# Two-layer transformer with sparse and latent attention, gated merge, and MLP

A Trainium2 kernel in raw Bass, and a series of changes to it. Each change is traced through the code, then its result is given.

The kernel runs two layers over 512 tokens of width 1024, kept transposed in `x`, and applies a final norm. The Sync queue streams weight slabs into the two halves of `stage`; the Scalar and Vector engines split each slab into a high and a low part in `wsplit`, and `three` multiplies the parts on the Tensor engine into PSUM banks. Vector, Scalar and Pool between them evacuate, rotate, scale and split the projections into views of `area` that different phases reuse, and the gates pass through `gates_dram`. Most hand-offs are counted semaphores whose thresholds grow with the layer index `l`; `s_const` counts the five initial loads and `s_init` the four initial on-chip writes.

## The inputs

The reference program's inputs, by name, type and shape:

~~~text
x: float32 [1, 512, 1024]
attn_norm: float32 [2, 1024]
w_in: float32 [2, 1024, 3768]
cmp_pe: float32 [2, 2, 32, 64]
cmp_w1: float32 [2, 2, 2048, 256]
cmp_w2: float32 [2, 2, 256, 64]
nsa_w_o: float32 [2, 512, 1024]
mla_q_norm: float32 [2, 256]
mla_kv_norm: float32 [2, 128]
mla_w_uq: float32 [2, 256, 768]
mla_w_ukv: float32 [2, 128, 1024]
mla_w_o: float32 [2, 512, 1024]
w_out: float32 [2, 1024, 1024]
mlp_norm: float32 [2, 1024]
w_up: float32 [2, 1024, 4096]
w_down: float32 [2, 4096, 1024]
final_norm: float32 [1024]
~~~

## The kernel

This version passes the check below. Parts that the changes do not touch are left out, as marked.

~~~python
from contextlib import ExitStack
import concourse.bass as bass
from concourse import mybir
F32 = mybir.dt.float32
R32 = mybir.dt.float32r
BF16 = mybir.dt.bfloat16
ACT = mybir.ActivationFunctionType
ALU = mybir.AluOpType
AX = mybir.AxisListType
P = 128
L = 2
S = 512
D = 1024
KT = D // P
QT = S // P
HD = 64
HEADS = 8
PAIRS = HEADS // 2
N_CMP = 31
NC = 32
EPS = 1e-6
TINY = 1e-30
NSA_SCALE = HD ** -0.5
MLA_SCALE = 96 ** -0.5
U_Q, U_KS, U_KW, U_V, U_KC, U_VC, U_MISC, U_CQ, U_CKV = 0, 4, 5, 6, 8, 9, 10, 11, 13
U_GATE, U_W1, U_W2K, U_W2V, U_MLA, U_WO, U_OUT, U_MLP = 14, 30, 38, 39, 40, 44, 52, 60
QUARTERS = 4
U_QUARTER = 2 * KT
NU = U_MLP + QUARTERS * U_QUARTER
G_Q, G_KS, G_KW, G_KC, G_VC, G_MISC, G_CQ, G_CKV = 0, 4, 5, 6, 7, 8, 9, 11
G_GATE, G_MLA, G_OUT, G_MLP = 12, 28, 44, 52
NG = G_MLP + QUARTERS * U_QUARTER
ROPE_TILES = [0, 1, 2, 3, G_KS, G_KW, G_KC]
WUSED0 = 2
GFREE0 = KT + 2
PR_ATTN, PR_MLP, PR_QN, PR_KVN, PR_PE, NPAR = 0, 8, 16, 18, 19, 51
NSA_JOBS = [(t, e, br, qt) for t in range(PAIRS) for e in range(2) for br in range(2) for qt in range(QT)]
MLA_JOBS = [(t, e, 0, qt) for t in range(PAIRS) for e in range(2) for qt in range(QT)]
NJ = len(NSA_JOBS) + len(MLA_JOBS)
NSA_PASSES = len(NSA_JOBS) // QT
NHP = NJ // QT
PT_STEP = 384
PT_LEN = 3 * PT_STEP + S
LAG_SCALE, LAG_T, LAG_LO, LAG_PV, LAG_OHI, LAG_OLO = 1, 2, 3, 4, 5, 6
AREA = 13312
class Chain:
    def __init__(self, eng, sem):
        self.eng, self.sem, self.n = eng, sem, 0
    def restart(self):
        self.eng.sem_clear(self.sem)
        self.n = 0
    def mark(self, ins):
        ins.then_inc(self.sem, 1)
        self.n += 1
    def wait(self):
        self.eng.wait_ge(self.sem, self.n)
def build(nc, units, params, x_in, tables, cf32, cmasks, gates_dram, out):
    ctx = ExitStack()
    with ctx:
        def sb(name, shape, dt):
            return ctx.enter_context(nc.sbuf_tensor(name, shape, dt))
        def bank(name):
            return ctx.enter_context(nc.psum_tensor(name, [P, 512], F32))
        def sem(name):
            return ctx.enter_context(nc.semaphore(name))
        x = sb("x", [P, KT, S], F32)
        stage = sb("stage", [P, 2, 1024], F32)
        wsplit = sb("wsplit", [P, 2, 2, 1024], R32)
        xg = sb("xg", [P, 2, KT, S], R32)
        area = sb("area", [P, AREA], R32)
        area_b = sb("area_b", [P, 2 * 2 * PT_LEN], R32)
        pcT = sb("pcT", [P, 2, 2, S], R32)
        cn = sb("cn", [P, 2, 3, S], R32)
        vblk = sb("vblk", [P, 2, 4, P], R32)
        F = sb("F", [P, 8, S], F32)
        Y = sb("Y", [P, 2, S], F32)
        rs = sb("rs", [P, S], F32)
        kpe = sb("kpe", [P, S], F32)
        rope = sb("rope", [P, 3, S], F32)
        constf = sb("constf", [P, 2, P], F32)
        constb = sb("constb", [P, 3, P], BF16)
        ones = sb("ones", [P, P], F32)
        par_all = sb("par_all", [P, L * NPAR + KT], F32)
        par = sb("par", [P, NPAR], F32)
        rc = sb("rc", [P, 3, QT], F32)
        gt = sb("gt", [P, QT, 24], F32)
        small = sb("small", [P, 4, 17], F32)
# ... lines 88 to 90 left out
        QS = area[:, 0:4096].rearrange("p (h n) -> p h n", h=HEADS)
        KN = area[:, 4096:8192].rearrange("p (b g c n) -> p b g c n", b=2, g=2, c=2)
        VN = area[:, 8192:13312].rearrange("p (c b t n) -> p c b t n", c=2, b=2, t=QT)
        MQ = area[:, 0:4096].rearrange("p (s e c n) -> p s e c n", s=2, e=2, c=2)
        MK = area[:, 4096:8192].rearrange("p (s e c n) -> p s e c n", s=2, e=2, c=2)
        MV = area[:, 8192:11264].rearrange("p (s c t n) -> p s c t n", s=2, c=2, t=QT)
        H = area[:, 0:8192].rearrange("p (c m n) -> p c m n", c=2, m=KT)
        PT = area_b[:, :].rearrange("p (s c n) -> p s c n", s=2, c=2)
        TB = area_b[:, 0:4096].rearrange("p (k c j n) -> p k c j n", k=2, c=2, j=16)
        HK = area_b[:, 4096:4352].rearrange("p (c j n) -> p c j n", c=2, j=2)
        kcmp = area_b[:, S + PT_STEP:S + PT_STEP + 4 * NC].rearrange("p (c n) -> p c n", c=2)
        HV = area_b[:, 4352:5376].rearrange("p (c j g n) -> p c j g n", c=2, j=2, g=2)
        ident, mask01 = constf[:, 0, :], constf[:, 1, :].rearrange("p (q n) -> p q n", q=QT)
        identb, causal = constb[:, 0, :], constb[:, 1, :]
        cmask = constb[:, 2, :].rearrange("p (q n) -> p q n", q=QT)
        cosN, sinN, tabM = rope[:, 0, :], rope[:, 1, :], rope[:, 2, :]
        G = [bank("G0"), bank("G1")]
        SB = [bank("S0"), bank("S1")]
        TP = [bank("T0"), bank("T1")]
        O = [bank("O0"), bank("O1")]
        def sems(*names):
            return [sem(n) for n in names]
        eps = small[:, 0, 16:17]
        tbf = F[:, 0:2, :].rearrange("p a n -> p (a n)")
        final = [F[:, 4, :], F[:, 5, :], F[:, 6, :], F[:, 7, :], F[:, 0, :], F[:, 1, :], Y[:, 0, :], Y[:, 1, :]]
        def pt_view(slot, c, qt):
            if qt < 3:
                t = PT[:, slot, c, 0:QT * PT_STEP].rearrange("p (k n) -> p k n", n=PT_STEP)
                return t[:, 0:qt + 1, qt * P:(qt + 1) * P]
            t = PT[:, slot, c, P:P + QT * PT_STEP].rearrange("p (k n) -> p k n", n=PT_STEP)
            return t[:, 0:QT, 2 * P:3 * P]
        def tp_view(i, qt):
            return TP[i][:, 0:(qt + 1) * P].rearrange("p (k n) -> p k n", n=P)
        def pair_ends(n, j):
            return j + 1 == len(n) or n[j + 1][0] != n[j][0]
        s_const, s_init = sems("s_const", "s_init")
        s_w = sems("s_w0", "s_w1")
        s_whi, s_wlo = sems("s_whi", "s_wlo")
# ... lines 129 to 133 left out
        s_xhi, s_xlo = sems("s_xhi", "s_xlo")
        s_rot, s_roped = sems("s_rot", "s_roped")
        s_rhi, s_rlo, s_kl = sems("s_rhi", "s_rlo", "s_kl")
        s_vz, s_vhi, s_vlo = sems("s_vz", "s_vhi", "s_vlo")
# ... lines 138 to 151 left out
        s_pv = sem("s_pv")
        s_ohi, s_olo = sems("s_ohi", "s_olo")
        s_mready, s_mhi, s_mlo = sems("s_mready", "s_mhi", "s_mlo")
        s_mab, s_mg, s_mghi, s_mglo = sems("s_mab", "s_mg", "s_mghi", "s_mglo")
        s_hsq, s_hhi, s_hlo = sems("s_hsq", "s_hhi", "s_hlo")
        s_fin, s_out = sems("s_fin", "s_out")
        s_stand = sem("s_stand")
        s_dvec = sem("s_dvec")
        block = ctx.enter_context(nc.Block())
        @block.sync
        def _(sp):
            sp.dma_start(stage[:, 0, :], units[0]).then_inc(s_w[0], 16)
            sp.dma_start(stage[:, 1, :], units[1]).then_inc(s_w[1], 16)
            with sp.Fori(1, L * NU // 2 + 1) as i:
                for s in range(2):
                    sp.wait_ge(s_wlo, i * 2 + (s - 1))
                    sp.dma_start(stage[:, s, :], units[bass.ds(i * 2 + s, 1)].rearrange("o p n -> (o p) n"))\
                        .then_inc(s_w[s], 16)
            for m in range(KT):
                sp.wait_ge(s_fin, m + 1)
                sp.dma_start(out[m], final[m]).then_inc(s_out, 16)
            sp.wait_ge(s_w[0], 16 * (L * NU // 2 + 1))
            sp.wait_ge(s_w[1], 16 * (L * NU // 2 + 1))
            sp.wait_ge(s_out, 16 * KT)
        @block.gpsimd
        def _(pool):
            pool.dma_start(x[:, :, :], x_in).then_inc(s_const, 16)
            pool.dma_start(par_all[:, :], params).then_inc(s_const, 16)
            pool.dma_start(rope[:, :, :], tables).then_inc(s_const, 16)
            pool.dma_start(constf[:, :, :], cf32).then_inc(s_const, 16)
            pool.dma_start(F[:, 4, 0:3 * P].rearrange("p (c n) -> p c n", c=3), cmasks).then_inc(s_const, 16)
            pool.memset(ones[:, :], 1.0).then_inc(s_init, 1)
            pool.memset(vblk[:, :, :, :].bitcast(F32), 0.0).then_inc(s_init, 1)
            pool.wait_ge(s_const, 80)
            with pool.Fori(0, L) as l:
                pool.wait_ge(s_par, l + 1)
                pool.sem_inc(s_stand, 1)
                for c in range(2):
                    for br in range(2):
                        zeros = VN[:, c, br, :, :].rearrange("p t (z n) -> p t z n", n=HD)
                        ins = pool.memset(zeros[:, :, 0:5:2, :].bitcast(F32), 0.0)
                ins.then_inc(s_vz, 1)
                for r, g in enumerate(ROPE_TILES):
                    pool.wait_ge(s_gfree, l * NG + (g + 1 + GFREE0))
                    if r >= 2:
                        pool.wait_ge(s_roped, l * 7 + (r - 1))
                    if r == 0:
                        pool.wait_ge(s_vz, l * 2 + 1)
                    elif ROPE_TILES[r - 1] in (G_KS, G_KW):
                        pool.wait_ge(s_kl, l * 2 + (ROPE_TILES[r - 1] - G_KS + 1))
                    for q in range(4):
                        o = q ^ 1
                        ins = pool.tensor_tensor(F[32 * q:32 * q + 32, r % 2, :], Y[32 * o:32 * o + 32, g % 2, :],
                                                 sinN[32 * o:32 * o + 32, :], ALU.mult)
                    ins.then_inc(s_rot, 1)
                    if g in (G_KS, G_KW):
                        br = g - G_KS
                        pool.wait_ge(s_rot, l * 7 + (r + 1))
                        pool.wait_ge(s_rhi, l * 6 + (r + 1))
                        for gr in range(2):
                            src = F[64 * gr:64 * gr + 64, 3 + r % 2, :]
                            for half in range(2):
                                ins = pool.tensor_tensor(KN[64 * half:64 * half + 64, br, gr, 1, :], src,
                                                         KN[64 * gr:64 * gr + 64, br, gr, 0, :], ALU.subtract)
                        ins.then_inc(s_kl, 1)
                for i in range(2 * KT):
                    pool.wait_ge(s_ty, l * 16 + (i + 1))
                    pool.sem_inc(s_stand, 1)
                    pool.dma_start(gates_dram[i], Y[:, i % 2, :]).then_inc(s_gst[i % 2], 16)
                pool.wait_ge(s_rot, l * 7 + 7)
                pool.wait_ge(s_pv, l * NHP + NSA_PASSES)
                pool.sem_inc(s_stand, 1)
                for s in range(2):
                    for c in range(2):
                        ins = pool.memset(MV[:, s, c, :, HD:2 * HD].bitcast(F32), 0.0)
                ins.then_inc(s_vz, 1)
                pool.wait_ge(s_gst[0], l * 128 + 128)
                pool.wait_ge(s_gst[1], l * 128 + 128)
                for m in range(KT):
                    if m < 2:
                        pool.wait_ge(s_plo, l * NJ + NJ)
                    else:
                        pool.wait_ge(s_mab, l * KT + (m - 1))
                    pool.sem_inc(s_stand, 1)
                    pool.dma_start(F[:, m % 2, :], gates_dram[m]).then_inc(s_gld[m % 2], 16)
                    pool.dma_start(F[:, 2 + m % 2, :], gates_dram[KT + m]).then_inc(s_gld[m % 2], 16)
                with pool.Fori(0, QUARTERS) as f:
                    for m in range(KT):
                        pool.wait_ge(s_gfree, l * NG + f * U_QUARTER + (G_MLP + m + 1 + GFREE0))
                        if m >= 2:
                            pool.wait_ge(s_hlo, l * (QUARTERS * KT) + f * KT + (m - 1))
                        pool.tensor_tensor(F[:, m % 2, :], Y[:, m % 2, :], Y[:, m % 2, :], ALU.mult)\
                            .then_inc(s_hsq, 1)
        @block.scalar
        def _(act):
            def split_hi(half, u):
                s = u % 2
                act.wait_ge(s_w[s], half * 16 + (u // 2 + 1) * 16)
                act.wait_ge(s_wused, half * 2 + (u + 1))
                act.activation(wsplit[:, s, 0, :], stage[:, s, :], ACT.Copy).then_inc(s_whi, 1)
            def squares(n, x_ready, gains):
                for m in range(KT):
                    act.wait_ge(s_gfree, x_ready + m)
                    if m >= 2:
                        act.wait_ge(s_sqadd, n * KT + (m - 1))
                    act.activation(F[:, m % 2, :], x[:, m, :], ACT.Square).then_inc(s_sq, 1)
                    if gains is not None:
                        act.activation(xg[:, 0, m, :], x[:, m, :], ACT.Copy, scale=par[:, gains + m:gains + m + 1])\
                            .then_inc(s_xhi, 1)
            def root(n, columns):
                act.wait_ge(s_ms, n + 1)
                if columns:
                    act.activation(rc[:, 2, :], TP[0][:, 0:QT], ACT.Sqrt, scale=1.0 / D, bias=eps)
                act.activation(F[:, 3, :], SB[0][:, :], ACT.Sqrt, scale=1.0 / D, bias=eps).then_inc(s_rms, 1)
# ... lines 266 to 276 left out
                        act.wait_ge(s_trans, l * NJ + (job0 + j + 1))
                        if hp >= 2:
                            act.wait_ge(s_pv, l * NHP + (hp - 1))
                        act.activation(pt_view(hp % 2, 0, n[j][3]), tp_view(j % 2, n[j][3]), ACT.Copy)\
                            .then_inc(s_phi, 1)
                    j = i - LAG_OHI
                    if 0 <= j < len(n) and pair_ends(n, j):
                        pc = start_pair + n[j][0]
                        act.wait_ge(s_pv, l * NHP + ((job0 + j) // QT + 1))
                        act.activation(xg[:, 0, pc, :], O[pc % 2][:, :], ACT.Copy).then_inc(s_ohi, 1)
            def mla_proj(l, p):
                s, g, hi0 = p % 2, G_MLA + 4 * p, 4 * p + 1
                split_hi(l * (NU // 2), U_MLA + p + 1)
                if p >= 2:
                    act.wait_ge(s_pv, l * NHP + (NSA_PASSES + 2 * (p - 1)))
                for e in range(2):
                    act.wait_ge(s_gfree, l * NG + (g + e + 1 + GFREE0))
                    act.activation(MQ[:, s, e, 0, :], Y[:, e, :], ACT.Copy, scale=MLA_SCALE).then_inc(s_mhi, 1)
                act.wait_ge(s_mready, l * 12 + (3 * p + 3))
                for e in range(2):
                    ins = act.activation(MK[0:64, s, e, 0, :], G[0][64 * e:64 * e + 64, :], ACT.Copy)
                ins.then_inc(s_mhi, 1)
                act.wait_ge(s_wused, l * NU + (U_MLA + p + 1 + WUSED0))
                src = G[1][:, :].rearrange("p (t e n) -> p t e n", t=QT, e=2)
                dst = MV[:, s, 0, :, :].rearrange("p t (z n) -> p t z n", n=HD)
                act.activation(dst[:, :, 0:3:2, :], src, ACT.Copy).then_inc(s_mhi, 1)
            def gate_tanh(l, i):
                act.wait_ge(s_gfree, l * NG + (G_GATE + i + 1 + GFREE0))
                act.activation(Y[:, i % 2, :], Y[:, i % 2, :], ACT.Tanh, scale=0.5).then_inc(s_ty, 1)
            act.wait_ge(s_const, 80)
            act.wait_ge(s_init, 4)
            split_hi(0, 0)
            with act.Fori(0, L) as l:
                half = l * (NU // 2)
                def ahead(u):
                    split_hi(half, u + 1)
                act.wait_ge(s_par, l + 1)
                squares(l * 2, l * NG + (GFREE0 - KT + 1), PR_ATTN)
                ahead(0)
                root(l * 2, True)
                for r in range(4):
                    if r > 0:
                        ahead(r)
                    act.wait_ge(s_roped, l * 7 + (r + 1))
                    q = F[:, 3 + r % 2, :]
                    act.activation(QS[0:64, 2 * r, :], q[0:64], ACT.Copy, scale=NSA_SCALE)
                    act.activation(QS[64:128, 2 * r + 1, :], q[64:128], ACT.Copy, scale=NSA_SCALE).then_inc(s_rhi, 1)
                for br in range(2):
                    ahead(U_KS + br)
                    act.wait_ge(s_roped, l * 7 + (5 + br))
                    for gr in range(2):
                        k = F[64 * gr:64 * gr + 64, 3 + br, :]
                        for hf in range(2):
                            ins = act.activation(KN[64 * hf:64 * hf + 64, br, gr, 0, :], k, ACT.Copy)
                    ins.then_inc(s_rhi, 1)
                ahead(U_V)
                ahead(U_V + 1)
                act.wait_ge(s_rs, l * 2 + 1)
                act.wait_ge(s_wused, l * NU + (U_V + 2 + WUSED0))
                for tt in range(QT):
                    src = SB[tt // 2][:, 256 * (tt % 2):256 * (tt % 2) + 256].rearrange("p (b g n) -> p b g n", b=2, g=2)
# ... lines 338 to 444 left out
        def _(dve):
            chain = Chain(dve, s_dvec)
            def split_lo(half, u):
                s = u % 2
                dve.wait_ge(s_whi, half * 2 + (u + 1))
                dve.tensor_tensor(wsplit[:, s, 1, :], stage[:, s, :], wsplit[:, s, 0, :], ALU.subtract)\
                    .then_inc(s_wlo, 1)
            def rest(out_ap, full, scale, hi):
                return dve.scalar_tensor_tensor(out_ap, full, scale, hi, ALU.mult, ALU.subtract)
            def norm_sum(n, gains):
                for m in range(KT):
                    dve.wait_ge(s_sq, n * KT + (m + 1))
                    if m == 0:
                        dve.tensor_copy(F[:, 2, :], F[:, 0, :]).then_inc(s_sqadd, 1)
                    else:
                        dve.wait_ge(s_sqadd, n * KT + m)
                        dve.tensor_tensor(F[:, 2, :], F[:, 2, :], F[:, m % 2, :], ALU.add).then_inc(s_sqadd, 1)
                    if gains is not None:
                        dve.wait_ge(s_xhi, n * KT + (m + 1))
                        rest(xg[:, 1, m, :], x[:, m, :], par[:, gains + m:gains + m + 1], xg[:, 0, m, :])\
                            .then_inc(s_xlo, 1)
            def norm_end(n, columns):
                dve.wait_ge(s_rms, n + 1)
                if columns:
                    chain.mark(dve.reciprocal(rc[:, 0, :], rc[:, 2, :]))
                    chain.wait()
                    dve.tensor_scalar(rc[:, 1, :], rc[:, 0, :], 0.5, None, ALU.mult)
                dve.reciprocal(rs[:, :], F[:, 3, :]).then_inc(s_rs, 1)
                dve.wait_ge(s_const, 80)
                dve.wait_ge(s_rs, n + 1)
            def jobs(l, job0, n, start_pair, gated, hook):
# ... lines 476 to 497 left out
                        dve.tensor_tensor(pt_view(hp % 2, 1, n[j][3]), tp_view(j % 2, n[j][3]),
                                          pt_view(hp % 2, 0, n[j][3]), ALU.subtract).then_inc(s_plo, 1)
                    j = i - LAG_OLO
                    if 0 <= j < len(n) and pair_ends(n, j):
                        pc = start_pair + n[j][0]
                        dve.wait_ge(s_ohi, l * 8 + (pc + 1))
                        dve.tensor_tensor(xg[:, 1, pc, :], O[pc % 2][:, :], xg[:, 0, pc, :], ALU.subtract)\
                            .then_inc(s_olo, 1)
            def mla_proj(l, p):
                s, g, hi0 = p % 2, G_MLA + 4 * p, 4 * p + 1
                split_lo(l * (NU // 2), U_MLA + p + 1)
                for e in range(2):
                    dve.wait_ge(s_mready, l * 12 + (3 * p + e + 1))
                    dve.tensor_tensor(Y[:, e, :], G[e][:, :], tabM, ALU.mult).then_inc(s_gfree, 1)
                for e in range(2):
                    dve.wait_ge(s_mhi, l * 17 + (hi0 + e + 1))
                    rest(MQ[:, s, e, 1, :], Y[:, e, :], MLA_SCALE, MQ[:, s, e, 0, :]).then_inc(s_mlo, 1)
                dve.wait_ge(s_mhi, l * 17 + (hi0 + 3))
                for e in range(2):
                    ins = dve.tensor_tensor(MK[0:64, s, e, 1, :], G[0][64 * e:64 * e + 64, :], MK[0:64, s, e, 0, :],
                                            ALU.subtract)
                ins.then_inc(s_gfree, 1)
                dve.wait_ge(s_mhi, l * 17 + (hi0 + 4))
                src = G[1][:, :].rearrange("p (t e n) -> p t e n", t=QT, e=2)
                hi = MV[:, s, 0, :, :].rearrange("p t (z n) -> p t z n", n=HD)
                lo = MV[:, s, 1, :, :].rearrange("p t (z n) -> p t z n", n=HD)
                dve.tensor_tensor(lo[:, :, 0:3:2, :], src, hi[:, :, 0:3:2, :], ALU.subtract).then_inc(s_gfree, 1)
            dve.sem_inc(s_gfree, GFREE0)
            dve.memset(eps, EPS).then_inc(s_init, 1)
            dve.wait_ge(s_const, 80)
            dve.tensor_copy(constb[:, :, :].rearrange("p c n -> p (c n)"), F[:, 4, 0:3 * P]).then_inc(s_init, 1)
            split_lo(0, 0)
            with dve.Fori(0, L) as l:
                half = l * (NU // 2)
                def ahead(u):
                    split_lo(half, u + 1)
                def evac(g, u, dst):
                    dve.wait_ge(s_wused, l * NU + (u + 1 + WUSED0))
                    dve.tensor_tensor(dst, G[g % 2][:, :], rs[:, :], ALU.mult).then_inc(s_gfree, 1)
                def own(g):
                    dve.wait_ge(s_gfree, l * NG + (g + 1 + GFREE0))
                def q_lo(r):
                    dve.wait_ge(s_rhi, l * 6 + (r + 1))
                    q = F[:, 3 + r % 2, :]
                    rest(QS[64:128, 2 * r, :], q[0:64], NSA_SCALE, QS[0:64, 2 * r, :])
                    rest(QS[0:64, 2 * r + 1, :], q[64:128], NSA_SCALE, QS[64:128, 2 * r + 1, :]).then_inc(s_rlo, 1)
                def rotate(r, g, u, between=None):
                    evac(g, u, Y[:, g % 2, :])
                    own(g)
                    chain.mark(dve.tensor_tensor(F[:, 2, :], Y[:, g % 2, :], cosN, ALU.mult))
                    if between is not None:
                        between()
                    dve.wait_ge(s_rot, l * 7 + (r + 1))
                    chain.wait()
                    dve.tensor_tensor(F[:, 3 + r % 2, :], F[:, 2, :], F[:, r % 2, :], ALU.add).then_inc(s_roped, 1)
                chain.restart()
                dve.tensor_copy(par[:, :], par_all[:, bass.ds(l * NPAR, NPAR)]).then_inc(s_par, 1)
                dve.wait_ge(s_par, l + 1)
                norm_sum(l * 2, PR_ATTN)
                ahead(0)
                norm_end(l * 2, True)
# ... lines 559 to 703 left out
                def merged_lo(m):
                    dve.wait_ge(s_mghi, l * KT + (m + 1))
                    rest(H[:, 1, m, :], F[:, 6 + m % 2, :], 0.5, H[:, 0, m, :]).then_inc(s_mglo, 1)
# ... lines 707 to 740 left out
                                .then_inc(s_hlo, 1)
            dve.wait_ge(s_gfree, L * NG + GFREE0)
            norm_sum(L * 2, None)
            norm_end(L * 2, False)
            for m in range(KT):
                dve.scalar_tensor_tensor(final[m], x[:, m, :], par_all[:, L * NPAR + m:L * NPAR + m + 1], rs[:, :],
                                         ALU.mult, ALU.mult).then_inc(s_fin, 1)
        @block.tensor
        def _(pe):
            def three(dst, a, b, first, last, check=False):
                pe.matmul(dst, a(0), b(0), start=first, stop=False, skip_group_check=check)
                pe.matmul(dst, a(0), b(1), start=False, stop=False, skip_group_check=check)
                return pe.matmul(dst, a(1), b(0), start=False, stop=last, skip_group_check=check)
            def wtile(u, k, width=P):
                return lambda c: wsplit[:, u % 2, c, k * width:(k + 1) * width]
            def rows(t, k):
                return lambda c: t[:, c, k, :]
            def tile(dst, u, t, first=None):
                for k in range(KT):
                    if first is not None:
                        first(k)
                    ins = three(dst, wtile(u, k), rows(t, k), k == 0, k == KT - 1)
                ins.then_inc(s_wused, 1)
            def mean_square(n, columns):
                pe.wait_ge(s_sqadd, n * KT + KT)
                if columns:
                    for tt in range(QT):
                        pe.matmul(TP[0][:, tt:tt + 1], F[:, 2, tt * P:(tt + 1) * P], ones[:, 0:1], start=True, stop=True)
                pe.matmul(SB[0][:, :], ones[:, :], F[:, 2, :], start=True, stop=True).then_inc(s_ms, 1)
            pe.sem_inc(s_wused, WUSED0)
            pe.wait_ge(s_init, 4)
            pe.wait_ge(s_const, 80)
            with pe.Fori(0, L) as l:
                def unit(u):
                    pe.wait_ge(s_wlo, l * NU + (u + 1))
                def free(g):
                    pe.wait_ge(s_gfree, l * NG + (g + 1 + GFREE0 - 2))
                def project(g, u, first=None):
                    unit(u)
                    free(g)
                    tile(G[g % 2][:, :], u, xg, first)
                project(0, 0, lambda k: pe.wait_ge(s_xlo, l * 16 + (k + 1)))
                mean_square(l * 2, True)
                for g in range(1, 6):
                    project(g, g)
                pe.wait_ge(s_rms, l * 2 + 1)
                for hf in range(2):
                    unit(U_V + hf)
                    for tt in range(QT):
                        dst = SB[tt // 2][:, 256 * (tt % 2):256 * (tt % 2) + 256]
                        for k in range(4):
                            ins = three(dst, lambda c: xg[:, c, 4 * hf + k, tt * P:(tt + 1) * P], wtile(U_V + hf, k, 256),
                                        hf == 0 and k == 0 and tt % 2 == 0, hf == 1 and k == 3, True)
                    ins.then_inc(s_wused, 1)
                project(G_KC, U_KC)
                project(G_VC, U_VC)
                unit(U_MISC)
                for tt in range(QT):
                    for k in range(KT):
                        three(TP[1][:, 24 * tt:24 * tt + 24], lambda c: xg[:, c, k, tt * P:(tt + 1) * P],
                              lambda c: wsplit[:, U_MISC % 2, c, k * P:k * P + 24], k == 0, k == KT - 1)
# ... lines 802 to 812 left out
                def hidden_T(kind):
                    pe.wait_ge(s_const, 80)
                    pe.wait_ge(s_hs, l * 2 + (kind + 1))
                    for c in range(2):
                        ins = pe.transpose(TP[kind][:, 64 * c:64 * c + 64], F[0:64, 2 + kind, P * c:P * c + P],
                                           ident[0:64, 0:64])
                    ins.then_inc(s_hT, 1)
# ... lines 820 to 864 left out
                def nsa_scores(i):
                    t, e, br, qt = NSA_JOBS[i]
                    w = (qt + 1) * P
                    for c in range(2):
                        pe.matmul(SB[i % 2][:, 0:w], QS[:, 2 * t + e, qt * P:w], KN[:, br, t // 2, c, 0:w],
                                  start=(c == 0), stop=False)
                def mla_scores(i):
                    t, e, _, qt = MLA_JOBS[i]
                    w = (qt + 1) * P
                    if qt == 0:
                        pe.wait_ge(s_mlo, l * 9 + (2 + 2 * t + e))
                        pe.wait_ge(s_gfree, l * NG + (G_MLA + 4 * t + 4 + GFREE0))
                    three(SB[i % 2][:, 0:w], lambda c: MQ[:, t % 2, e, c, qt * P:w], lambda c: MK[:, t % 2, e, c, 0:w],
                          True, False)
                def nsa_values(hp):
                    t, e, br, _ = NSA_JOBS[hp * QT]
                    dst = O[t % 2]
                    if e == 0 and br == 0:
                        if t >= 2:
                            pe.wait_ge(s_olo, l * 8 + (t - 1))
                        three(dst[:, :], lambda c: vblk[:, c, t, :], lambda c: pcT[:, t // 2, c, :], True, False)
                    col = 128 * (t // 2) + (64 if e == 0 else 0)
                    return dst, lambda kt: (lambda c: VN[:, c, br, kt, col:col + P]), False, e == 1 and br == 1
                def mla_values(hp):
                    t, e, _, _ = MLA_JOBS[hp * QT]
                    if e == 0:
                        pe.wait_ge(s_olo, l * 8 + (PAIRS + t - 1))
                    return O[t % 2], lambda kt: (lambda c: MV[:, t % 2, c, kt, 64 * e:64 * e + P]), e == 0, e == 1
                def jobs(job0, n, scores, values, hook):
                    for i in range(len(n) + LAG_PV + 1):
# ... lines 895 to 973 left out
def _columns(w, cols):
    import numpy as np
    w = w[:, cols]
    return np.ascontiguousarray(w.reshape(-1, P, w.shape[1]).transpose(1, 0, 2)).reshape(P, -1)
def _units(w):
    import numpy as np
    r = np.arange
    slabs = np.zeros((L * NU + 2, P, 1024), np.float32)
    for l in range(L):
        n = l * NU
        wi, w1, w2 = w["w_in"][l], w["cmp_w1"][l], w["cmp_w2"][l]
        def put(u, slab):
            slabs[n + u, :, :slab.shape[1]] = slab
        for t in range(4):
            put(U_Q + t, _columns(wi, r(128 * t, 128 * t + 128)))
        put(U_KS, _columns(wi, r(768, 896)))
        put(U_KW, _columns(wi, r(1024, 1152)))
        v = _columns(wi, np.concatenate([r(896, 1024), r(1152, 1280)]))
        put(U_V, v[:, 0:1024])
        put(U_V + 1, v[:, 1024:2048])
        put(U_KC, _columns(wi, r(512, 640)))
        put(U_VC, _columns(wi, r(640, 768)))
        put(U_MISC, _columns(wi, np.concatenate([r(1280, 1304), r(1264, 1304), r(1688, 1720), r(1704, 1720), r(1688, 1704)])))
        for t in range(2):
            put(U_CQ + t, _columns(wi, r(1304 + 128 * t, 1432 + 128 * t)))
        put(U_CKV, _columns(wi, r(1560, 1688)))
        for i in range(2 * KT):
            put(U_GATE + i, _columns(wi, r(1720 + 128 * i, 1848 + 128 * i)))
        for kind in range(2):
            slab = _columns(w1[kind], r(256))
            for i in range(4):
                put(U_W1 + 4 * kind + i, slab[:, 1024 * i:1024 * i + 1024])
        put(U_W2K, _columns(w2[0], np.concatenate([r(64), r(64)])))
        put(U_W2V, _columns(w2[1], r(64)))
        for p in range(PAIRS):
            head = np.concatenate([r(96), r(80, 96), r(64, 80)])
            uq = _columns(w["mla_w_uq"][l], np.concatenate([192 * p + head, 192 * p + 96 + head]))
            kv = [256 * p + 128 * e + o + r(64) for o in (0, 64) for e in range(2)]
            put(U_MLA + p, np.concatenate([uq, _columns(w["mla_w_ukv"][l], np.concatenate(kv))], axis=1))
        for m in range(KT):
            c = r(128 * m, 128 * m + 128)
            put(U_WO + m, np.concatenate([_columns(w["nsa_w_o"][l], c), _columns(w["mla_w_o"][l], c)], axis=1))
            put(U_OUT + m, _columns(w["w_out"][l], c))
            for f in range(QUARTERS):
                put(U_MLP + f * U_QUARTER + m, _columns(w["w_up"][l], D * f + c))
                put(U_MLP + f * U_QUARTER + KT + m, _columns(w["w_down"][l][D * f:D * f + D], c))
    return slabs
def _params(w):
    import numpy as np
    cols = []
    for l in range(L):
        for name in ("attn_norm", "mlp_norm", "mla_q_norm", "mla_kv_norm"):
            cols.append(w[name][l].reshape(-1, P).T)
        for kind in range(2):
            cols.append(w["cmp_pe"][l, kind].reshape(16, P).T)
    cols.append(w["final_norm"].reshape(-1, P).T)
    return np.ascontiguousarray(np.concatenate(cols, axis=1))
def _constants():
    import numpy as np
    def angles(d):
        inv = np.float32(10000.0) ** (-np.arange(0, d, 2, dtype=np.float32) / np.float32(d))
        a = np.arange(S, dtype=np.float32)[None, :] * inv.astype(np.float32)[:, None]
        return np.cos(a).astype(np.float32), np.sin(a).astype(np.float32)
    c, s = angles(64)
    cm, sm = angles(32)
    tables = np.stack([np.concatenate([c, c, c, c]), np.concatenate([s, -s, s, -s]),
                       np.concatenate([np.ones((64, S), np.float32), cm, cm, -sm, sm])], axis=1)
    q = np.arange(P)
    seen = (16 * np.arange(NC) + 31)[None, None, :] <= (P * np.arange(QT)[None, :, None] + q[:, None, None])
    seen &= (np.arange(NC) < N_CMP)[None, None, :]
    eye = np.eye(P, dtype=np.float32)
    cf = np.stack([eye, seen.reshape(P, P).astype(np.float32)], axis=1)
    neg = np.float32(-1e30)
    cb = np.stack([eye, np.where(q[None, :] <= q[:, None], 0, neg), np.where(seen.reshape(P, P), 0, neg)], axis=1)
    return np.ascontiguousarray(tables.astype(np.float32)), cf, np.ascontiguousarray(cb.astype(np.float32))
def kernel(**inputs):
    import numpy as np
    import concourse.bacc as bacc
    from concourse import mybir as mb
    from concourse.bass_utils import run_bass_kernel_spmd as run
    w = {k: np.asarray(v) for k, v in inputs.items()}
    tables, cf, cb = _constants()
    arrays = {
        "units": _units(w), "params": _params(w), "tables": tables, "cf32": cf, "cmasks": cb,
        "x_in": np.ascontiguousarray(w["x"][0].T.reshape(KT, P, S).transpose(1, 0, 2)),
    }
    nc = bacc.Bacc("TRN2", target_bir_lowering=False, num_devices=1)
    ins = {k: nc.dram_tensor(k, v.shape, mb.dt.from_np(v.dtype), kind="ExternalInput").ap() for k, v in arrays.items()}
    gates = nc.dram_tensor("gates", (2 * KT, P, S), mb.dt.float32, kind="Internal").ap()
    out = nc.dram_tensor("out", (KT, P, S), mb.dt.float32, kind="ExternalOutput").ap()
    build(nc, ins["units"], ins["params"], ins["x_in"], ins["tables"], ins["cf32"], ins["cmasks"], gates, out)
    r = run(nc, [arrays], core_ids=[0])
    return np.ascontiguousarray(r.results[0]["out"].reshape(D, S).T).reshape(1, S, D)
~~~

## The check

Each version is built for the chip and then run in the instruction-level simulator with its race detector on. The run must end, and the outputs must be finite and agree with the reference within bounds. A version can fail by a data race (a PSUM bank conflict among them), a semaphore race, a deadlock, NaN or inf, wrong values, a read of memory that it has not written, or a refusal by the build. The simulator fills memory that was never written with NaN and refuses most reads of bytes that still belong to an earlier tile.

## Change 1, to the kernel above

~~~diff
--- before.py
+++ after.py
@@ -54,7 +54,7 @@
         self.n += 1
     def wait(self):
         self.eng.wait_ge(self.sem, self.n)
-def build(nc, units, params, x_in, tables, cf32, cmasks, gates_dram, out):
+def build(nc, units, params, x_in, tables, cf32, cbf16, gates_dram, out):
     ctx = ExitStack()
     with ctx:
         def sb(name, shape, dt):
@@ -179,7 +179,7 @@
             pool.dma_start(par_all[:, :], params).then_inc(s_const, 16)
             pool.dma_start(rope[:, :, :], tables).then_inc(s_const, 16)
             pool.dma_start(constf[:, :, :], cf32).then_inc(s_const, 16)
-            pool.dma_start(F[:, 4, 0:3 * P].rearrange("p (c n) -> p c n", c=3), cmasks).then_inc(s_const, 16)
+            pool.dma_start(constb[:, :, :], cbf16).then_inc(s_const, 16)
             pool.memset(ones[:, :], 1.0).then_inc(s_init, 1)
             pool.memset(vblk[:, :, :, :].bitcast(F32), 0.0).then_inc(s_init, 1)
             pool.wait_ge(s_const, 80)
@@ -304,7 +304,7 @@
                 act.wait_ge(s_gfree, l * NG + (G_GATE + i + 1 + GFREE0))
                 act.activation(Y[:, i % 2, :], Y[:, i % 2, :], ACT.Tanh, scale=0.5).then_inc(s_ty, 1)
             act.wait_ge(s_const, 80)
-            act.wait_ge(s_init, 4)
+            act.wait_ge(s_init, 3)
             split_hi(0, 0)
             with act.Fori(0, L) as l:
                 half = l * (NU // 2)
@@ -768,7 +768,7 @@
                         pe.matmul(TP[0][:, tt:tt + 1], F[:, 2, tt * P:(tt + 1) * P], ones[:, 0:1], start=True, stop=True)
                 pe.matmul(SB[0][:, :], ones[:, :], F[:, 2, :], start=True, stop=True).then_inc(s_ms, 1)
             pe.sem_inc(s_wused, WUSED0)
-            pe.wait_ge(s_init, 4)
+            pe.wait_ge(s_init, 3)
             pe.wait_ge(s_const, 80)
             with pe.Fori(0, L) as l:
                 def unit(u):
@@ -1029,6 +1029,7 @@
     cols.append(w["final_norm"].reshape(-1, P).T)
     return np.ascontiguousarray(np.concatenate(cols, axis=1))
 def _constants():
+    import ml_dtypes
     import numpy as np
     def angles(d):
         inv = np.float32(10000.0) ** (-np.arange(0, d, 2, dtype=np.float32) / np.float32(d))
@@ -1045,7 +1046,7 @@
     cf = np.stack([eye, seen.reshape(P, P).astype(np.float32)], axis=1)
     neg = np.float32(-1e30)
     cb = np.stack([eye, np.where(q[None, :] <= q[:, None], 0, neg), np.where(seen.reshape(P, P), 0, neg)], axis=1)
-    return np.ascontiguousarray(tables.astype(np.float32)), cf, np.ascontiguousarray(cb.astype(np.float32))
+    return np.ascontiguousarray(tables.astype(np.float32)), cf, cb.astype(ml_dtypes.bfloat16)
 def kernel(**inputs):
     import numpy as np
     import concourse.bacc as bacc
@@ -1054,13 +1055,13 @@
     w = {k: np.asarray(v) for k, v in inputs.items()}
     tables, cf, cb = _constants()
     arrays = {
-        "units": _units(w), "params": _params(w), "tables": tables, "cf32": cf, "cmasks": cb,
+        "units": _units(w), "params": _params(w), "tables": tables, "cf32": cf, "cbf16": cb,
         "x_in": np.ascontiguousarray(w["x"][0].T.reshape(KT, P, S).transpose(1, 0, 2)),
     }
     nc = bacc.Bacc("TRN2", target_bir_lowering=False, num_devices=1)
     ins = {k: nc.dram_tensor(k, v.shape, mb.dt.from_np(v.dtype), kind="ExternalInput").ap() for k, v in arrays.items()}
     gates = nc.dram_tensor("gates", (2 * KT, P, S), mb.dt.float32, kind="Internal").ap()
     out = nc.dram_tensor("out", (KT, P, S), mb.dt.float32, kind="ExternalOutput").ap()
-    build(nc, ins["units"], ins["params"], ins["x_in"], ins["tables"], ins["cf32"], ins["cmasks"], gates, out)
+    build(nc, ins["units"], ins["params"], ins["x_in"], ins["tables"], ins["cf32"], ins["cbf16"], gates, out)
     r = run(nc, [arrays], core_ids=[0])
     return np.ascontiguousarray(r.results[0]["out"].reshape(D, S).T).reshape(1, S, D)
~~~

The change has the Pool queue load the bfloat16 array `cbf16` straight into `constb`, and lowers the `s_init` waits on the Scalar and Tensor engines from 4 to 3. Two things are to be checked: whether `F[:, 4, 0:3 * P]` holds the mask data when the remaining `dve.tensor_copy` into `constb` reads it, and whether `s_init` at 3 covers every initial write its waiters rely on.

Pool's five initial loads now write `x`, `par_all`, `rope`, `constf` and `constb`, and together bring `s_const` to 80. Vector then passes `dve.wait_ge(s_const, 80)` and issues `dve.tensor_copy(constb[:, :, :].rearrange("p c n -> p (c n)"), F[:, 4, 0:3 * P])`. Row 4 of `F` was filled by the load that has been replaced. The next printed writer of that row is `rotate`, which writes `F[:, 3 + r % 2, :]` inside Vector's layer loop, behind this copy on the same queue. `squares` writes only rows 0 and 1. The copy therefore reads 384 columns of `F` that nothing has written, and on a chip it would overwrite the loaded masks with stray bytes.

`s_init` still receives four increments: `ones` and `vblk` on Pool, `eps` and the copy on Vector. A wait for 3 can be met by `ones`, `eps` and the copy while `vblk` is still being cleared, which is a second fault. It is met later, because the copy reads `F` before it can deliver its increment.

Verdict: it reads memory that it has not written, or goes out of bounds.

Result: the version read memory that it had not written, or went out of bounds.

~~~text
RuntimeError: Attempt to read data for sbuf tensor F (id: 15) accessed memory that's uninitialized
~~~

## Change 2, to the kernel above

~~~diff
--- before.py
+++ after.py
@@ -768,7 +768,7 @@
                         pe.matmul(TP[0][:, tt:tt + 1], F[:, 2, tt * P:(tt + 1) * P], ones[:, 0:1], start=True, stop=True)
                 pe.matmul(SB[0][:, :], ones[:, :], F[:, 2, :], start=True, stop=True).then_inc(s_ms, 1)
             pe.sem_inc(s_wused, WUSED0)
-            pe.wait_ge(s_init, 4)
+            pe.wait_ge(s_init, 3)
             pe.wait_ge(s_const, 80)
             with pe.Fori(0, L) as l:
                 def unit(u):
~~~

The change lowers the Tensor engine's opening wait on `s_init` from 4 to 3 and leaves the four increments and the Scalar engine's wait as they were. Two things are to be checked: whether every Tensor engine read of `constb`, `ones` and `vblk` is ordered after its initial write, and whether a wait for 3 is well defined when Pool and Vector both increment `s_init`.

The Tensor engine's first reads come in `project(0, 0, ...)`, which starts with `unit(0)`, a wait for `s_wlo` at 1. That increment comes from `split_lo(0, 0)`, which waits for `s_whi` at 1. The Scalar engine supplies it in `split_hi(0, 0)`, placed after its own `act.wait_ge(s_init, 4)`. Through this chain all four initial writes precede every Tensor engine read of `constb`, `ones` and `vblk`.

The four increments come from two queues. Pool adds one for `ones`, then one for `vblk`; Vector adds one for `eps`, then one for the copy into `constb`. A count of 3 can mean `ones`, `vblk` and `eps`, or `ones`, `eps` and the copy. Vector's copy waits only for `s_const`, so nothing places its increment after `pe.wait_ge(s_init, 3)` has passed.

The wait may thus be met by either set, and Vector's step of `s_init` from 3 to 4 races with it. On a chip the data reads would still be safe through the Scalar engine's wait; the rule that is broken is that of a well-defined wait.

Verdict: it fails with a semaphore race.

Result: the version failed with a semaphore race.

~~~text
SemaphoreRace: DVE (I-2176) increments semaphore 101:s_init from 3 to 4 and is not ordered after PE (I-4336)'s wait for it >= 3, which can be met by Pool (I-105) (incremented it to 2), Pool (I-106) (incremented it to 3) and also by Pool (I-105) (incremented it to 2) and this update: on hardware the wait may pass after either.
~~~

## Change 3, to the kernel above

~~~diff
--- before.py
+++ after.py
@@ -54,7 +54,7 @@
         self.n += 1
     def wait(self):
         self.eng.wait_ge(self.sem, self.n)
-def build(nc, units, params, x_in, tables, cf32, cmasks, gates_dram, out):
+def build(nc, units, params, x_in, tables, cf32, cbf16, gates_dram, out):
     ctx = ExitStack()
     with ctx:
         def sb(name, shape, dt):
@@ -179,7 +179,7 @@
             pool.dma_start(par_all[:, :], params).then_inc(s_const, 16)
             pool.dma_start(rope[:, :, :], tables).then_inc(s_const, 16)
             pool.dma_start(constf[:, :, :], cf32).then_inc(s_const, 16)
-            pool.dma_start(F[:, 4, 0:3 * P].rearrange("p (c n) -> p c n", c=3), cmasks).then_inc(s_const, 16)
+            pool.dma_start(constb[:, :, :], cbf16).then_inc(s_const, 16)
             pool.memset(ones[:, :], 1.0).then_inc(s_init, 1)
             pool.memset(vblk[:, :, :, :].bitcast(F32), 0.0).then_inc(s_init, 1)
             pool.wait_ge(s_const, 80)
@@ -304,7 +304,7 @@
                 act.wait_ge(s_gfree, l * NG + (G_GATE + i + 1 + GFREE0))
                 act.activation(Y[:, i % 2, :], Y[:, i % 2, :], ACT.Tanh, scale=0.5).then_inc(s_ty, 1)
             act.wait_ge(s_const, 80)
-            act.wait_ge(s_init, 4)
+            act.wait_ge(s_init, 3)
             split_hi(0, 0)
             with act.Fori(0, L) as l:
                 half = l * (NU // 2)
@@ -525,7 +525,6 @@
             dve.sem_inc(s_gfree, GFREE0)
             dve.memset(eps, EPS).then_inc(s_init, 1)
             dve.wait_ge(s_const, 80)
-            dve.tensor_copy(constb[:, :, :].rearrange("p c n -> p (c n)"), F[:, 4, 0:3 * P]).then_inc(s_init, 1)
             split_lo(0, 0)
             with dve.Fori(0, L) as l:
                 half = l * (NU // 2)
@@ -768,7 +767,7 @@
                         pe.matmul(TP[0][:, tt:tt + 1], F[:, 2, tt * P:(tt + 1) * P], ones[:, 0:1], start=True, stop=True)
                 pe.matmul(SB[0][:, :], ones[:, :], F[:, 2, :], start=True, stop=True).then_inc(s_ms, 1)
             pe.sem_inc(s_wused, WUSED0)
-            pe.wait_ge(s_init, 4)
+            pe.wait_ge(s_init, 3)
             pe.wait_ge(s_const, 80)
             with pe.Fori(0, L) as l:
                 def unit(u):
@@ -1029,6 +1028,7 @@
     cols.append(w["final_norm"].reshape(-1, P).T)
     return np.ascontiguousarray(np.concatenate(cols, axis=1))
 def _constants():
+    import ml_dtypes
     import numpy as np
     def angles(d):
         inv = np.float32(10000.0) ** (-np.arange(0, d, 2, dtype=np.float32) / np.float32(d))
@@ -1045,7 +1045,7 @@
     cf = np.stack([eye, seen.reshape(P, P).astype(np.float32)], axis=1)
     neg = np.float32(-1e30)
     cb = np.stack([eye, np.where(q[None, :] <= q[:, None], 0, neg), np.where(seen.reshape(P, P), 0, neg)], axis=1)
-    return np.ascontiguousarray(tables.astype(np.float32)), cf, np.ascontiguousarray(cb.astype(np.float32))
+    return np.ascontiguousarray(tables.astype(np.float32)), cf, cb.astype(ml_dtypes.bfloat16)
 def kernel(**inputs):
     import numpy as np
     import concourse.bacc as bacc
@@ -1054,13 +1054,13 @@
     w = {k: np.asarray(v) for k, v in inputs.items()}
     tables, cf, cb = _constants()
     arrays = {
-        "units": _units(w), "params": _params(w), "tables": tables, "cf32": cf, "cmasks": cb,
+        "units": _units(w), "params": _params(w), "tables": tables, "cf32": cf, "cbf16": cb,
         "x_in": np.ascontiguousarray(w["x"][0].T.reshape(KT, P, S).transpose(1, 0, 2)),
     }
     nc = bacc.Bacc("TRN2", target_bir_lowering=False, num_devices=1)
     ins = {k: nc.dram_tensor(k, v.shape, mb.dt.from_np(v.dtype), kind="ExternalInput").ap() for k, v in arrays.items()}
     gates = nc.dram_tensor("gates", (2 * KT, P, S), mb.dt.float32, kind="Internal").ap()
     out = nc.dram_tensor("out", (KT, P, S), mb.dt.float32, kind="ExternalOutput").ap()
-    build(nc, ins["units"], ins["params"], ins["x_in"], ins["tables"], ins["cf32"], ins["cmasks"], gates, out)
+    build(nc, ins["units"], ins["params"], ins["x_in"], ins["tables"], ins["cf32"], ins["cbf16"], gates, out)
     r = run(nc, [arrays], core_ids=[0])
     return np.ascontiguousarray(r.results[0]["out"].reshape(D, S).T).reshape(1, S, D)
~~~

The change loads `constb` directly from a bfloat16 input `cbf16`, removes the Vector engine's copy from `F[:, 4, 0:3 * P]`, and lowers both `s_init` waits to 3. Two things are to be checked: whether every reader of `constb` is ordered after its load through `s_const`, and whether the `s_init` increments that remain reach 3 only after `ones`, `vblk` and `eps` are written.

Pool issues five loads, each adding 16 to `s_const`, and the fifth now writes all of `constb`. Five times 16 is 80, so a wait for 80 needs the full count of every load, and no partial mix of DMA engine completions can meet it. `identb`, `causal` and `cmask` are the views of `constb`, and Pool, Scalar, Vector and the Tensor engine each wait for `s_const` at 80 before their layer loops, so a reader on any of them follows the load. The array is stacked to shape 128 by 3 by 128 in the order of those views, and source and destination are both bfloat16. The removed copy was the reader that needed mask data in row 4 of `F`, so that row need not be filled at the start.

Three increments of `s_init` remain: Pool's memsets of `ones` and `vblk`, and Vector's memset of `eps`. Each is attached to the writing instruction itself. Both waits ask for 3, the whole total, so only one set of increments can meet them. All three buffers are written when either wait passes, and neither engine asks for a fourth increment.

Verdict: it passes the check.

Result: the version passed the check.

## Change 4, on top of change 3

~~~diff
--- before.py
+++ after.py
@@ -215,12 +215,11 @@
                                                          KN[64 * gr:64 * gr + 64, br, gr, 0, :], ALU.subtract)
                         ins.then_inc(s_kl, 1)
                 for i in range(2 * KT):
+                    pool.wait_ge(s_const, 80)
                     pool.wait_ge(s_ty, l * 16 + (i + 1))
-                    pool.sem_inc(s_stand, 1)
                     pool.dma_start(gates_dram[i], Y[:, i % 2, :]).then_inc(s_gst[i % 2], 16)
-                pool.wait_ge(s_rot, l * 7 + 7)
+                pool.wait_ge(s_const, 80)
                 pool.wait_ge(s_pv, l * NHP + NSA_PASSES)
-                pool.sem_inc(s_stand, 1)
                 for s in range(2):
                     for c in range(2):
                         ins = pool.memset(MV[:, s, c, :, HD:2 * HD].bitcast(F32), 0.0)
@@ -228,6 +227,7 @@
                 pool.wait_ge(s_gst[0], l * 128 + 128)
                 pool.wait_ge(s_gst[1], l * 128 + 128)
                 for m in range(KT):
+                    pool.wait_ge(s_const, 80)
                     if m < 2:
                         pool.wait_ge(s_plo, l * NJ + NJ)
                     else:
~~~

The change drops two `s_stand` increments and the `s_rot` wait on Pool, and puts `s_const` waits ahead of the `s_ty` and `s_pv` waits and at the head of the gate-load loop. Two things are to be checked: whether each store to `gates_dram` starts only after the Tanh has written its `Y` slot, and whether the `MV` memset follows every earlier access to the bytes it shares with `VN`.

`gate_tanh` works in place on `Y[:, i % 2, :]`, and its activation carries `.then_inc(s_ty, 1)`, 16 per layer. Pool keeps `pool.wait_ge(s_ty, l * 16 + (i + 1))` directly in front of the store, so store `i` starts after Tanh `i` has completed. The added `s_const` waits ask for 80, which Pool already saw before its layer loop. The removed `sem_inc` lines made Pool wait for nothing.

`VN` covers columns 8192 to 13311 of `area` and `MV` 8192 to 11263. With `NSA_PASSES` 16 and `NHP` 24, Pool's `s_pv` wait asks for 16 in layer 0 and 40 in layer 1, and it stands before the memset. Matmuls complete in program order, as the Trainium skill states under "TensorE: Matmul & The Clock Gate", so all sixteen passes have read `VN`. The value writes feed those passes, and Pool waited for its own zero fill through `s_vz` at `r == 0`. The dropped `s_rot` wait counted multiplies that write `F[:, r % 2, :]`, outside `area`, and `rotate` on Vector waits for each of them itself.

Verdict: it passes the check.

Result: the version passed the check.

## Change 5, on top of change 3

~~~diff
--- before.py
+++ after.py
@@ -1045,7 +1045,7 @@
     cf = np.stack([eye, seen.reshape(P, P).astype(np.float32)], axis=1)
     neg = np.float32(-1e30)
     cb = np.stack([eye, np.where(q[None, :] <= q[:, None], 0, neg), np.where(seen.reshape(P, P), 0, neg)], axis=1)
-    return np.ascontiguousarray(tables.astype(np.float32)), cf, cb.astype(ml_dtypes.bfloat16)
+    return np.ascontiguousarray(tables.astype(np.float32)), cf, np.ascontiguousarray(cb.astype(np.float32))
 def kernel(**inputs):
     import numpy as np
     import concourse.bacc as bacc
~~~

The change makes `_constants` return the mask array as float32 again, so that the `cbf16` input is float32 in DRAM while `constb` stays bfloat16. Two things are to be checked: whether the Pool-issued DMA into `constb` may convert from float32 to bfloat16, and whether `identb`, `causal` and `cmask` hold the intended values once `s_const` reaches 80.

The `cbf16` tensor is declared from the NumPy array by `mb.dt.from_np(v.dtype)`, so it is now float32 in DRAM, while `constb` is declared `BF16`. The load is `pool.dma_start(constb[:, :, :], cbf16)`, issued from Pool. The Trainium skill, under "DMA: Bandwidth & Descriptors", allows a cast during a DMA on the software descriptor path, which is the path of a DMA issued from Pool. Both sides have shape 128 by 3 by 128, so only the element type changes on the way, and the build has a legal transfer.

The array stacks the identity, the causal mask and the compressed mask, in the order in which `identb`, `causal` and `cmask` view `constb`. Its values are 0, 1 and -1e30. Zero and one are exact in bfloat16, and -1e30 stays finite because bfloat16 has float32's exponent range.

The load still adds 16, and five loads give 80. `pe.wait_ge(s_const, 80)` therefore passes only with the converted masks in place. `s_init` keeps its three increments and its waits for 3.

Verdict: it passes the check.

Result: the version passed the check.
